# A change to a kernel

A Trainium2 kernel in Tile. Each change is traced through the code before it is run; then its result is given, and at the end why.

## The inputs

From the reference program:

~~~python
D_MODEL = 1024
BATCH = 1
SEQ = 256
DEPTH = 2
HEAD_DIM = 64
ROPE_THETA = 10000.0
SWA_HEADS = 16
SWA_KV_HEADS = 4
SWA_WINDOW = 128
SWA_BLOCK = 128
SWA_Q = SWA_HEADS * HEAD_DIM
SWA_KV = SWA_KV_HEADS * HEAD_DIM
SWA_IN = SWA_Q + 2 * SWA_KV
NSA_HEADS = 16
NSA_KV_HEADS = 4
CMP_LEN = 32
CMP_STRIDE = 16
CMP_HIDDEN = 256
SEL_BLOCK = 64
SEL_TOPN = 16
NSA_WINDOW = 512
NSA_QCHUNK = 32
SEL_FORCE = 1e4
NSA_Q = NSA_HEADS * HEAD_DIM
NSA_KV = NSA_KV_HEADS * HEAD_DIM
NSA_IN = NSA_Q + 6 * NSA_KV + 3 * NSA_HEADS
D_FF = 3584
N_EXPERTS = 8
TOP_K = 2
DN_ALPHA = (2 * DEPTH) ** 0.25
DN_BETA = (8 * DEPTH) ** -0.25
LN_EPS = 1e-5
NEG_INF = -1e30
N_EVEN = (DEPTH + 1) // 2
N_ODD = DEPTH // 2
kernel_name = 'hybrid_swa_sink_nsa_moe_deepnorm'
~~~

The reference program's inputs, by name, type and shape:

~~~text
x: float32 [1, 256, 1024]
a_w_in: float32 [1, 1024, 1536]
a_w_out: float32 [1, 1024, 1024]
a_sinks: float32 [1, 16]
b_w_in: float32 [1, 1024, 2608]
b_w_out: float32 [1, 1024, 1024]
b_cmp_pos_k: float32 [1, 32, 64]
b_cmp_pos_v: float32 [1, 32, 64]
b_cmp_k_w1: float32 [1, 2048, 256]
b_cmp_k_w2: float32 [1, 256, 64]
b_cmp_v_w1: float32 [1, 2048, 256]
b_cmp_v_w2: float32 [1, 256, 64]
ffn_w_gate: float32 [1, 1024, 3584]
ffn_w_up: float32 [1, 1024, 3584]
ffn_w_down: float32 [1, 3584, 1024]
moe_router: float32 [1, 1024, 8]
moe_w_gate: float32 [1, 8, 1024, 3584]
moe_w_up: float32 [1, 8, 1024, 3584]
moe_w_down: float32 [1, 8, 3584, 1024]
ln_gain: float32 [2, 2, 1024]
ln_bias: float32 [2, 2, 1024]
~~~

## The kernel

This version passes the check below. Parts that the changes do not touch are left out, as marked.

~~~python
from contextlib import ExitStack
import numpy as np
import concourse.bass as bass
import concourse.tile as tile
from concourse import mybir
from concourse._compat import with_exitstack
F32 = mybir.dt.float32
F32R = mybir.dt.float32r
BF16 = mybir.dt.bfloat16
I32 = mybir.dt.int32
U32 = mybir.dt.uint32
AF = mybir.ActivationFunctionType
OP = mybir.AluOpType
AX = mybir.AxisListType
P = 128
S = 256
NT = S // P
D = 1024
KT = D // P
HD = 64
NH = 16
# ... lines 22 to 32 left out
SWA_IN = 1536
NSA_IN = 2608
SCALE = HD ** -0.5
ALPHA = 4 ** 0.25
EPS = 1e-5
NEG = -1e30
CAP = 128
RAW = 6
LIVE = 3
# ... lines 42 to 47 stand in the diff
    inv = f32(1.0) / (f32(10000.0) ** (np.arange(0, HD, 2, dtype=f32) / f32(HD)))
    ang = np.arange(S, dtype=f32)[:, None] * inv[None, :].astype(f32)
    cos, sin = np.cos(ang).astype(f32), np.sin(ang).astype(f32)
    rope = np.stack([np.concatenate([cos, cos], 1), np.concatenate([-sin, sin], 1)], 1)
    rope = np.concatenate([rope, rope * f32(SCALE)], 1)
    i, j = np.arange(P)[:, None], np.arange(P)[None, :]
    tri = np.where(j <= i, 0.0, NEG)
    upper = np.where(j > i, 0.0, NEG)
    masks = np.stack([np.concatenate([tri] * 4, 1),
                      np.concatenate([upper, tri] * 2, 1)], 1)
    eye = np.eye(P)
    before = (i < j) * 1.0
# ... lines 60 to 68 left out
def trunk(ctx: ExitStack, tc: tile.TileContext, a, out, dbg=None):
    nc = tc.nc
    dbg = dbg or {}
    PE, ACT, DVE, POOL, SP = nc.tensor, nc.scalar, nc.vector, nc.gpsimd, nc.sync
    const = ctx.enter_context(tc.tile_pool(name="const", bufs=1))
    act = ctx.enter_context(tc.tile_pool(name="act", bufs=1))
    wts = ctx.enter_context(tc.tile_pool(name="wts", bufs=1))
    psum = ctx.enter_context(tc.tile_pool(name="psum", bufs=8, space=bass.MemoryType.PSUM))
    def bank(dtype=F32):
        return psum.tile([P, 512], dtype, name="ps", tag="ps")
# ... lines 79 to 82 left out
    xs = [act.tile([P, D], F32, name=f"x{t}") for t in range(NT)]
    SP.dma_start(cf[:, :P], a["cf"][:, :P])
    SP.dma_start(xs[0], a["x"][0, :P, :])
    ident, iota1, iota8, mhalf, own = (
        cf[:, :P], cf[:, P:2 * P], cf[:, 2 * P:2 * P + NE], cf[:, 2 * P + NE:2 * P + NE + 1], cf[:, 2 * P + NE + 1:])
    identb, before, ones = cbf[:, :P], cbf[:, P:2 * P], cbf[:, 2 * P:3 * P]
    mask_tri, mask_band = (cbf[:, 3 * P + 512 * k:3 * P + 512 * (k + 1)] for k in range(2))
    def split(hi, lo, src):
        ACT.activation(hi, src, AF.Copy)
        DVE.tensor_tensor(lo, src, hi.bitcast(F32), op=OP.subtract)
    PART = 2048
    order, raws, ready = [], [], []
    state = {"loaded": 0, "ahead": RAW, "more": None, "there": 0, "grain": 1}
    def new_raw():
# ... lines 97 to 103 stand in the diff
        n = max(i for i in range(1, part // cols + 1) if kt % i == 0)
        for k0 in range(0, kt, n):
            order.append((src[k0 * P:(k0 + n) * P, :], n, cols, exact))
    def load():
        while state["loaded"] < len(order) and len(raws) < state["ahead"]:
            src, n, cols, exact = order[state["loaded"]]
            state["loaded"] += 1
            raw, there = new_raw()
            raw = raw[:, :n * cols].rearrange("p (k f) -> p k f", k=n)
            SP.dma_start(raw, src.rearrange("(k p) f -> p k f", p=P))
            raws.append((raw, exact, there))
    def feed():
        load()
        raw, exact, there = raws.pop(0)
        state["there"] -= there
        if exact:
            n, cols = raw.shape[1:]
            hi, lo = (wts.tile([P, PART], F32R, name=x, tag=x, bufs=LIVE)[:, :n * cols]
                      .rearrange("p (k f) -> p k f", k=n) for x in ("hi", "lo"))
            step = min(n, state["grain"])
            for k in range(0, n, step):
                split(hi[:, k:k + step, :], lo[:, k:k + step, :], raw[:, k:k + step, :])
            ready.append((hi, lo))
        else:
            ready.append((raw,))
        load()
    def take(count=1, spare=None):
        spare = max(0, LIVE - count) if spare is None else spare
        while (raws or state["loaded"] < len(order)) and len(ready) < count + spare:
            feed()
        parts = ready[:count]
        del ready[:count]
        return parts
    def mm3(ps, lhs, w, first, last):
        (xh, xl), (wh, wl) = lhs, w
        PE.matmul(ps, xh, wh, start=first, stop=False)
        PE.matmul(ps, xh, wl, start=False, stop=False)
        PE.matmul(ps, xl, wh, start=False, stop=last)
    def gemm(ps, T, part, k0, kt, cols=slice(None)):
        wh, wl = part
        for k in range(wh.shape[1]):
            mm3(ps, (T[0][:, k0 + k, :], T[1][:, k0 + k, :]), (wh[:, k, cols], wl[:, k, cols]),
                k0 + k == 0, k0 + k == kt - 1)
    def new_T():
        return tuple(act.tile([P, KT, P], F32R, name=n, tag=n, bufs=2) for n in ("Th", "Tl"))
    def transposed(src):
        T = new_T()
        for h in range(2):
            ps = bank().rearrange("p (k t) -> p k t", k=4)
            for k in range(4):
                PE.transpose(ps[:, k, :], src[:, (4 * h + k) * P:(4 * h + k + 1) * P], ident)
            split(T[0][:, 4 * h:4 * h + 4, :], T[1][:, 4 * h:4 * h + 4, :], ps)
        return T
    class Lazy(dict):
        def __init__(self, make):
            super().__init__()
            self.make = make
# ... lines 161 to 167 stand in the diff
            Ts[0]
# ... lines 169 to 181 stand in the diff
        yield
    def after(n, g):
# ... lines 184 to 189 stand in the diff
                next(g, None)
        return side
    def together(*gens):
        gens = list(gens)
        while gens:
            gens = [g for g in gens if next(g, gens) is not gens]
    def together_gen(*gens):
        gens = list(gens)
        while gens:
            gens = [g for g in gens if next(g, gens) is not gens]
            yield
    def run(*gens):
        for g in gens:
            yield from g
    class Norm:
        def __init__(self, xs, i, j):
            self.xs = xs
            self.at = i, j
            self.st = [act.tile([P, 2, 6], F32, name="st", bufs=2) for _ in range(NT)]
        def load(self, gain, bias):
            i, j = self.at
            self.gain, self.bias = gain, bias
            for dst, src in ((gain, a["ln_gain"]), (bias, a["ln_bias"])):
                ACT.dma_start(dst, src[i, j:j + 1, :].to_broadcast([P, D]))
        def load_raw(self):
            gb = wts.tile([P, PART], F32, name="raw", tag="raw", bufs=RAW)
            self.load(gb[:, :D], gb[:, D:])
            return self
        def add(self, t, h, ps):
            s = slice(h * 512, (h + 1) * 512)
            DVE.scalar_tensor_tensor(self.xs[t][:, s], self.xs[t][:, s], ALPHA, ps, op0=OP.mult, op1=OP.add)
            self.stats(t, h)
        def stats(self, t, h):
            DVE.bn_stats(self.st[t][:, h, :], self.xs[t][:, h * 512:(h + 1) * 512])
        def moments(self, t):
            mv = act.tile([P, 4], F32, name="mv", bufs=2)
            DVE.bn_aggr(mv[:, 0:2], self.st[t])
            DVE.tensor_scalar_add(mv[:, 2:3], mv[:, 1:2], EPS)
            POOL.tensor_tensor(mv[:, 3:4], mv[:, 2:3], mhalf, op=OP.pow)
            return mv
        def apply(self, t):
            mv = self.moments(t)
            for h in range(2):
                s = slice(h * 512, (h + 1) * 512)
                v = self.xs[t][:, s]
                DVE.scalar_tensor_tensor(v, v, mv[:, 0:1], self.gain[:, s], op0=OP.subtract, op1=OP.mult)
                DVE.scalar_tensor_tensor(v, v, mv[:, 3:4], self.bias[:, s], op0=OP.mult, op1=OP.add)
        def close(self, t, Ts):
            if t == 1:
                Ts[0]
            self.apply(t)
    def out_half(oTs, norm, Ts):
        ps = [bank() for _ in range(NT)]
        parts = take(2, 1)
        for t in range(NT):
            for i, part in enumerate(parts):
                gemm(ps[t], oTs[t], part, i * KT // 2, KT)
            norm.add(t, 1, ps[t])
            norm.close(t, Ts)
    def keep(name, xs):
        if name in dbg:
            for t in range(NT):
                SP.dma_start(dbg[name][t * P:(t + 1) * P, :], xs[t])
    def rotate(pool, ps, t, n, scaled=0):
# ... lines 254 to 257 left out
        DVE.tensor_tensor(A, ps, tab(0, 0, HD), op=OP.mult)
        DVE.tensor_tensor(B[:, :, :H], ps[:, :, H:], tab(1, 0, H), op=OP.mult)
        DVE.tensor_tensor(B[:, :, H:], ps[:, :, :H], tab(1, H, HD), op=OP.mult)
        DVE.tensor_tensor(A, A, B, op=OP.add)
# ... lines 262 to 267 left out
    def queries(pool, dst, ps, t, gap=1):
        q = rotate(pool, ps.rearrange("p (h d) -> p h d", d=HD), t, 8, 1)
        qs = pool.tile([P, 8, 2, HD], F32R, name="qs", tag="p", bufs=PB)
        split(qs[:, :, 0, :], qs[:, :, 1, :], q)
        for _ in range(gap):
            yield
        for h in (0, 4):
            ACT.activation(dst[:, h:h + 4, :], four_T(qs[:, h:h + 4].bitcast(F32)), AF.Copy)
    def twice(k):
        return k.unsqueeze(2).to_broadcast([P, NKV, 2, HD])
    def keys(pool, hi, lo, ps, t):
# ... lines 279 to 281 left out
        yield
        ACT.activation(hi, four_T(kd[:, 0].bitcast(F32)), AF.Copy)
        ACT.activation(lo, four_T(kd[:, 1].bitcast(F32)), AF.Copy)
    def attention(units, done):
        units = list(units)
        n = len(units)
        for i in range(n + LAG + 1):
            for back in (1, LAG, 0, LAG + 1):
                if 0 <= i - back < n:
                    next(units[i - back], None)
                    if back == LAG + 1:
                        done(i - back)
            yield
    def out_first(oTs, norm):
        ps, cur = [], []
        def add(j):
            if j == 0:
                ps.extend(bank() for _ in range(NT))
            if j % 4 == 0:
                cur[:] = take(1, 1 + j // 4)
            wh, wl = cur[0]
            for t in range(NT):
                mm3(ps[t], (oTs[t][0][:, j, :], oTs[t][1][:, j, :]), (wh[:, j % 4, :], wl[:, j % 4, :]),
                    j == 0, j == KT - 1)
                if j == KT - 1:
                    norm.add(t, 0, ps[t])
        return add
    def pairs(units, oTs, norm):
        add = out_first(oTs, norm)
        every, ends = [], {}
        for j in range(KT):
            every += units(j)
            ends[len(every) - 1] = j
        def done(i):
            if ends.get(i, 0) > 0:
                add(ends[i] - 1)
        yield from attention(every, done)
        add(KT - 1)
    wa, wo = a["a_w_in"][0], a["a_w_out"][0]
    plan(wa[:, 1024:1536], part=PART // 2)
    for c in (0, 512):
        plan(wa[:, c:c + 512])
    for h in range(2):
        plan(wo[:, h * 512:(h + 1) * 512])
    def plan_swiglu(w):
        back = None
        for wg, wu, wd in w:
            for c in range(NFC):
                f = slice(c * FC, (c + 1) * FC)
                plan(wg[:, f])
                plan(wu[:, f])
                if back is not None:
                    plan(back)
                back = wd[f, :]
        plan(back)
    plan_swiglu([(a["ffn_w_gate"][0], a["ffn_w_up"][0], a["ffn_w_down"][0])])
    wb, wo = a["b_w_in"][0], a["b_w_out"][0]
# ... lines 339 to 353 stand in the diff
                 for e in range(dbg.get("experts", NE))])
    Ts = Lazy(lambda t: transposed(xs[t]))
    state["ahead"] = 2
    load()
    SP.dma_start(xs[1], a["x"][0, P:, :])
    state["ahead"] = RAW
    load()
    SP.dma_start(cf[:, P:], a["cf"][:, P:])
    SP.dma_start(cbf, a["cbf"])
# ... lines 363 to 366 left out
    with tc.tile_pool(name="swa", bufs=1) as pool:
# ... lines 368 to 370 left out
        qT = [pool.tile([P, NH, P], F32R, name=f"qT{t}") for t in range(NT)]
        def keys_values(ps, t):
            ps = ps.rearrange("p (h d) -> p h d", d=HD)
            ts = slice(t * P, (t + 1) * P)
            ACT.activation(v[:, t], ps[:, NKV:, :], AF.Copy)
            yield from keys(pool, kT[:, 0, :, ts], kT[:, 1, :, ts], ps[:, :NKV, :], t)
        def unit(t, j):
            g, nk = j // 2, (t + 1) * P
            hs = slice(2 * j, 2 * j + 2)
            mx = pool.tile([P, 6, 2], F32, name="mx", bufs=6)
            p = pool.tile([P, 2, S], F32, name="p", tag="p2", bufs=5)[:, :, :nk]
            ps = bank()[:, :2 * nk]
            s = ps.rearrange("p (h k) -> p h k", h=2)
            PE.matmul(ps, identb, (mask_band if t else mask_tri)[:, :2 * nk], start=True, stop=False,
                      skip_group_check=True)
            for i in range(2):
                for part in range(2):
                    PE.matmul(s[:, i, :], qT[t][:, 2 * j + i, :], kT[:, part, g, :nk], start=False,
                              stop=i == 1 and part == 1, skip_group_check=True)
# ... lines 390 to 393 left out
            yield
            DVE.tensor_tensor(mx[:, 2, :], mx[:, 1, :], nsink[:, 0, hs], op=OP.add)
            ACT.activation(mx[:, 3, :], mx[:, 2, :], AF.Exp)
            DVE.tensor_tensor(mx[:, 5, :], mx[:, 3, :], mx[:, 4, :], op=OP.add)
# ... lines 398 to 400 left out
            yield
            pb = bank()[:, :2 * nk]
            for k in range(t + 1):
                for i in range(2):
                    n = 2 * k + i
                    PE.transpose(pb[:, n * P:(n + 1) * P], p[:, i, k * P:(k + 1) * P], ident)
            pt = pool.tile([P, 2 * S], F32, name="pt", tag="pt", bufs=PT)[:, :2 * nk]
            ACT.activation(pt, pb, AF.Copy)
            yield
            po = bank()
            for k in range(t + 1):
                for i in range(2):
                    n = 2 * k + i
                    PE.matmul(po[i * HD:(i + 1) * HD, :P], v[:, k, g, :], pt[:, n * P:(n + 1) * P],
# ... lines 415 to 417 left out
        for _ in project(Ts, 512, ps_kv, 4):
            pass
        together(*weave(project(Ts, 512, ps_q[0]), run(*(keys_values(ps_kv[t], t) for t in range(NT)))))
        oTs = Lazy(lambda t: new_T())
        norm = Norm(xs, 0, 0).load_raw()
        att = pairs(lambda j: [unit(0, j), unit(1, j)], oTs, norm)
        rest = weave(project(Ts, 512, ps_q[1]),
                     run(*(queries(pool, qT[t][:, 0:8, :], ps_q[0][t], t) for t in range(NT))), after(2, att))
        together(*rest, *(after(t, queries(pool, qT[t][:, 8:16, :], ps_q[1][t], t, 3)) for t in range(NT)))
    Ts = Lazy(lambda t: transposed(xs[t]))
    out_half(oTs, norm, Ts)
    keep("x1", xs)
    def swiglu(pool, jobs, n, hbufs):
        def gate_up(ps, Ts, whole):
            if whole:
                parts = take(2)
                for t in range(n):
                    for i, part in enumerate(parts):
                        gemm(ps[t], Ts[t], part, i * KT // 2, KT)
            else:
                for i in range(2):
                    part, = take()
                    for t in range(n):
                        gemm(ps[t], Ts[t], part, i * KT // 2, KT)
        def down(c, hTs, ys, last, between=None):
            def add(t, i, part):
                for k in range(2):
                    for o in range(2):
                        mm3(ys[t][o], (hTs[t][0][:, 2 * i + k, :], hTs[t][1][:, 2 * i + k, :]),
                            (part[0][:, k, o * 512:(o + 1) * 512], part[1][:, k, o * 512:(o + 1) * 512]),
                            c == 0 and i + k == 0, c == NFC - 1 and i + k == 2)
            if last is None:
                for i in range(2):
                    part, = take()
                    for t in range(n):
                        add(t, i, part)
                    if i == 0 and between:
                        between()
            else:
                if between:
                    between()
                parts = take(2)
# ... lines 460 to 472 stand in the diff
                    ACT.activation(h, gs[t], AF.Silu)
                    hs.append(h)
                us = [bank() for _ in range(n)]
                gate_up(us, Ts, False)
                for t in range(n):
                    DVE.tensor_tensor(hs[t], hs[t], us[t], op=OP.mult)
                hTs = []
                def turn():
                    for t in range(n):
                        ps = bank().rearrange("p (k t) -> p k t", k=4)
                        for k in range(4):
                            PE.transpose(ps[:, k, :], hs[t][:, k * P:(k + 1) * P], ident)
                        hT = [pool.tile([P, 4, P], F32R, name=x, tag=x, bufs=hbufs) for x in ("hTh", "hTl")]
                        split(hT[0], hT[1], ps)
                        hTs.append(hT)
                if back:
                    back(turn)
                else:
                    turn()
                if ys is None:
                    ys = [[bank() for _ in range(2)] for _ in range(n)]
                follow(c)
# ... lines 495 to 500 stand in the diff
        def add_ffn(t, ys):
            for o in range(2):
                norm.add(t, o, ys[o])
            norm.close(t, Tb)
        swiglu(pool, [(Ts, lambda c: None, add_ffn)], NT, 2 * NT)
    Ts = Tb
    keep("x2", xs)
    rt = const.tile([P, KT, NE], F32, name="rt")
    gbT = const.tile([P, 2, KT], F32, name="gbT")
# ... lines 510 to 515 left out
    with tc.tile_pool(name="nsa", bufs=1) as pool:
# ... lines 517 to 529 left out
        qT = [pool.tile([P, NH, P], F32R, name=f"qT{t}") for t in range(NT)]
        kcc = pool.tile([P, NKV, 2, CP], F32R, name="kcc")
        vcc = pool.tile([P, 2, 4, 2, HD], F32, name="vcc")
        cT = [pool.tile([P, NKV, S], F32, name="cT", tag="p", bufs=PB) for _ in range(2)]
        def blocks_in(ps, t):
            ps = ps.rearrange("p (h d) -> p h d", d=HD)
            ds = []
            for k in range(2):
                src = rotate(pool, ps[:, :NKV, :], t, NKV) if k == 0 else ps[:, NKV:, :]
                d = pool.tile([P, NKV, 2, HD], F32, name="d", tag="pt", bufs=PT)
                ACT.activation(d, twice(src), AF.Copy)
                ds.append(d)
            yield
            for k in range(2):
                (ACT.copy if k else DVE.tensor_copy)(cT[k][:, :, t * P:(t + 1) * P], four_T(ds[k]))
        def compress():
            C = NKV * CP
            pb = bank()
            for k in range(2):
                PE.transpose(pb[:, k * 16:(k + 1) * 16], posn[:, k, :], ident[:16, :16])
            DVE.tensor_copy(posT, pb[:, :32].rearrange("p (a b) -> p a b", a=2))
            hc = bank().rearrange("p (k h) -> p k h", k=2)[:C]
            Xs = []
            for k in range(2):
                X = pool.tile([P, CMP_LEN // 2, NKV, CP], F32, name="X", tag="p", bufs=PB)
                POOL.memset(X[:, CMP_LEN // 4:, :, NCMP:], 0.0)
                for s in range(2):
                    rows = slice(s * HD, (s + 1) * HD)
                    for hf in range(2):
                        n, ls = CP - hf, slice(hf * 8, (hf + 1) * 8)
                        src = cT[k][rows].rearrange("p g (c l) -> p g l c", l=CMP_STRIDE)[:, :, s::2, hf:]
                        DVE.tensor_tensor(
                            X[rows, ls, :, :n].rearrange("p l g c -> p g l c"), src[:, :, :, :n],
                            posT[rows, k, ls].unsqueeze(1).unsqueeze(3).to_broadcast([HD, NKV, 8, n]), op=OP.add)
# ... lines 564 to 607 left out
        def selected(ps, t):
            ps = ps.rearrange("p (h d) -> p h d", d=HD)
            ts = slice(t * P, (t + 1) * P)
            ACT.activation(v[:, t, 0], ps[:, NKV:, :], AF.Copy)
            yield from keys(pool, kT[:, 0, :, 0, ts], kT[:, 1, :, 0, ts], ps[:, :NKV, :], t)
        def window(ps, t):
            ts = slice(t * P, (t + 1) * P)
            ACT.activation(v[:, t, 1].rearrange("p g d -> p (g d)")[:, :24], ps[:, 256:], AF.Copy)
            yield from keys(pool, kT[:, 0, :, 1, ts], kT[:, 1, :, 1, ts],
                            ps[:, :256].rearrange("p (h d) -> p h d", d=HD), t)
        def window_gates(ps, t):
            ACT.activation(v[:, t, 1].rearrange("p g d -> p (g d)")[:, 24:], ps[:, :232], AF.Copy)
            gt = gate[:, t].rearrange("p h b -> p (h b)")
            DVE.tensor_scalar_max(gt, ps[:, 232:], -80.0)
            ACT.activation(gt, gt, AF.Exp, scale=-1.0)
            DVE.tensor_scalar_add(gt, gt, 1.0)
            DVE.reciprocal(gt, gt)
            yield
        pcT = pool.tile([P, NT, 2, P], F32, name="pcT")
        def compressed(u):
            hs = slice(8 * u, 8 * u + 8)
            ps = bank().rearrange("p (t h a c) -> p t h a c", t=NT, h=8, c=CP)
            for t in range(NT):
                for i in range(8):
                    PE.matmul(ps[:, t, i].rearrange("p a c -> p (a c)"), qT[t][:, 8 * u + i, :],
                              kcc[:, 2 * u + i // G].rearrange("p a c -> p (a c)"), start=True, stop=True)
            pc = pool.tile([P, NT, 8, CP], F32, name="pc", bufs=1)
            sm = pool.tile([P, 3, NT, 8], F32, name="sm", bufs=1)
            def over(k):
                return cmask[:, :, k, :].unsqueeze(2).to_broadcast([P, NT, 8, CP])
            def per_head(x):
                return x.unsqueeze(3).to_broadcast([P, NT, 8, CP])
            DVE.tensor_tensor(pc, ps[:, :, :, 0, :], over(0), op=OP.add)
            DVE.tensor_tensor(pc, pc, ps[:, :, :, 1, :], op=OP.add)
            DVE.tensor_reduce(sm[:, 0], pc, axis=AX.X, op=OP.max)
            DVE.tensor_tensor(pc, pc, per_head(sm[:, 0]), op=OP.subtract)
            ACT.activation(pc, pc, AF.Exp)
            yield
            DVE.tensor_tensor(pc, pc, over(1), op=OP.mult)
            DVE.tensor_reduce(sm[:, 1], pc, axis=AX.X, op=OP.add)
            DVE.tensor_scalar_max(sm[:, 1], sm[:, 1], 1e-30)
            DVE.reciprocal(sm[:, 1], sm[:, 1])
            DVE.tensor_tensor(sm[:, 2], sm[:, 1], gate[:, :, hs, 0], op=OP.mult)
            DVE.tensor_tensor(pc, pc, per_head(sm[:, 2]), op=OP.mult)
            yield
            yield
            pb = bank()[:, :NT * P].rearrange("p (t q) -> p t q", t=NT)
            for t in range(NT):
                PE.transpose(pb[:, t, :], pc[:, t].rearrange("p h c -> p (h c)"), ident)
            ACT.activation(pcT[:, :, u, :], pb, AF.Copy)
        sums = {}
        def unit(t, j, heads):
            g, nk, n = j // 2, (t + 1) * P, len(heads)
            hs = slice(2 * j + heads[0], 2 * j + heads[0] + n)
            mx = pool.tile([P, 3, 2, 2], F32, name="mx", bufs=6)[:, :, :n, :]
            p = pool.tile([P, 512], F32, name="p", tag="pt", bufs=PT).rearrange("p (h b k) -> p h b k", h=n, b=2)
            ps = bank()
# ... lines 665 to 667 left out
            if t == 0:
                PE.matmul(*mask, start=True, stop=False, skip_group_check=True)
            for i, h in enumerate(heads):
                for part in range(2):
                    PE.matmul(s[:, i], qT[t][:, 2 * j + h, :], kT[:, part, g, :, :nk],
                              start=t > 0 and part == 0, stop=t == 0 and i + part == n, skip_group_check=True)
            if t > 0:
                PE.matmul(*mask, start=False, stop=True, skip_group_check=True)
# ... lines 676 to 680 left out
            yield
# ... lines 682 to 686 left out
            yield
            steps = [(i, br, k) for k in range(t + 1) for br in range(2) for i in range(n)]
            pb = bank()
            for m, (i, br, k) in enumerate(steps):
                PE.transpose(pb[:, m * P:(m + 1) * P], p[:, i, br, k * P:(k + 1) * P], ident)
            pt = pool.tile([P, 512], F32, name="pt", tag="pt", bufs=PT)
            ACT.activation(pt, pb, AF.Copy)
            yield
            if heads[0] == 0:
                sums[t, j] = bank()[:, :P]
            po = sums[t, j]
            for m, (i, br, k) in enumerate(steps):
                h = heads[i]
                PE.matmul(po[h * HD:(h + 1) * HD, :], v[:, k, br, g, :], pt[:, m * P:(m + 1) * P],
                          start=k + br == 0, stop=False, skip_group_check=True)
            if heads[-1] == 1:
# ... lines 703 to 728 stand in the diff
    gate = moe.tile([P, NT, 2, NE], F32, name="gate")
    idx = moe.tile([P, NT, 8], U32, name="idx")
    asg = moe.tile([P, NT, NE], F32, name="asg")
    asb = moe.tile([P, NT, NE], BF16, name="asb")
    x3p = [moe.tile([P, 3, D], BF16, name=f"x3p{t}") for t in range(NT)]
    zs, yTs, logits = {}, {}, {}
    def centre(t, mv):
        zs[t] = act.tile([P, D], F32, name="z", tag="Th", bufs=2)
        for h in range(2):
            s = slice(h * 512, (h + 1) * 512)
            DVE.tensor_scalar(zs[t][:, s], xs[t][:, s], mv[:, 0:1], mv[:, 3:4], op0=OP.subtract, op1=OP.mult)
    def turn(t):
        yT = yTs[t] = act.tile([P, KT, P], F32, name="yT", tag="Tl", bufs=2)
        for h in range(2):
            ps = bank().rearrange("p (k t) -> p k t", k=4)
            for k in range(4):
                PE.transpose(ps[:, k, :], zs[t][:, (4 * h + k) * P:(4 * h + k + 1) * P], ident)
            for k in range(4):
                i = 4 * h + k
                if t and h:
                    DVE.tensor_scalar(yT[:, i, :], ps[:, k, :], gbT[:, 0, i:i + 1], gbT[:, 1, i:i + 1],
                                      op0=OP.mult, op1=OP.add)
# ... lines 751 to 753 left out
    def router(t):
        logits[t] = bank()[:, :NE]
        for k in range(KT):
            PE.matmul(logits[t], yTs[t][:, k, :], rt[:, k, :], start=k == 0, stop=k == KT - 1)
    def top2(t):
# ... lines 759 to 762 left out
        DVE.tensor_tensor(asb[:, t], hot[:, t, 0], hot[:, t, 1], op=OP.add)
        DVE.tensor_tensor(asg[:, t], hot[:, t, 0], hot[:, t, 1], op=OP.add)
    def place(t):
        ps = bank()[:, :NE]
        for k in range(t):
            PE.matmul(ps, ones, asb[:, k, :], start=k == 0, stop=False)
        PE.matmul(ps, before, asb[:, t, :], start=t == 0, stop=True)
        DVE.scalar_tensor_tensor(slot[:, t], ps, 1.0, asg[:, t], op0=OP.add, op1=OP.mult)
    def share(t):
# ... lines 772 to 776 left out
        DVE.tensor_tensor(r, e, f, op=OP.mult)
        g, rest = gate[:, t, 0], gate[:, t, 1]
        DVE.tensor_scalar(g, hot[:, t, 0], f, None, op0=OP.mult)
        DVE.scalar_tensor_tensor(g, hot[:, t, 1], r, g, op0=OP.mult, op1=OP.add)
        DVE.tensor_copy(gates[:, t, :, 0], g)
        DVE.tensor_tensor(rest, g, gates[:, t, :, 0], op=OP.subtract)
        DVE.tensor_copy(gates[:, t, :, 1], rest)
        DVE.tensor_tensor(gates[:, t, :, 2], rest, gates[:, t, :, 1], op=OP.subtract)
    def natural(t):
        for h in range(2):
            s = slice(h * 512, (h + 1) * 512)
            for x, y, op in ((zs[t], norm.gain, OP.mult), (xs[t], norm.bias, OP.add)):
                (POOL if t > h else DVE).tensor_tensor(xs[t][:, s], x[:, s], y[:, s], op=op)
            ACT.activation(x3p[t][:, 0, s], xs[t][:, s], AF.Copy)
    def rest(t, h, k):
        s = slice(h * 512, (h + 1) * 512)
        if k == 0:
            DVE.tensor_tensor(zs[t][:, s], xs[t][:, s], x3p[t][:, 0, s], op=OP.subtract)
# ... lines 795 to 797 left out
    class Expert:
# ... lines 799 to 801 left out
        def cover(self):
            for h in range(2):
                self.banks[h] = bank()
                PE.matmul(self.banks[h], zeros, cbf[:, :512], start=True, stop=False, skip_group_check=True)
        def gather(self):
            pick = moe.tile([P, NT, CAP], BF16, name="pick", bufs=2)
# ... lines 808 to 810 left out
            def product(ps, h, k, part, t, **how):
                f = slice((4 * h + k) * P, (4 * h + k + 1) * P)
                PE.matmul(ps[:, k * P:(k + 1) * P], x3p[t][:, part, f], pick[:, t, :], **how)
            choose(0)
            if self.banks:
                yield
                for h in range(2):
                    for part in range(3):
                        for k in range(4):
                            product(self.banks[h], h, k, part, 0, start=False, stop=False, skip_group_check=True)
                    if h == 0:
                        yield
            choose(1)
            if self.banks:
                yield
            for h in range(2):
                if self.banks:
                    ps = self.banks[h]
                    for part in range(3):
                        for k in range(4):
                            product(ps, h, k, part, 1, start=False, stop=part == 2, skip_group_check=True)
                else:
                    ps = bank()
                    for k in range(4):
                        for part in range(3):
                            for t in range(NT):
                                product(ps, h, k, part, t, start=part + t == 0, stop=part + t == 3)
                split(*(x[:, 4 * h:4 * h + 4, :] for x in self.T), ps.rearrange("p (k s) -> p k s", k=4))
                yield
# ... lines 840 to 845 stand in the diff
            self.back = moe.tile([P, NT, P], F32R, name="back", bufs=2)
            ACT.activation(self.back, ps[:, :NT * P].rearrange("p (t q) -> p t q", t=NT), AF.Copy)
            ps = bank()
            for t in range(NT):
                PE.matmul(ps[:, :3], pick[:, t, :], self.gate(t), start=t == 0, stop=t == NT - 1)
            self.share = moe.tile([P, 1], F32, name="share", bufs=2)
            DVE.tensor_reduce(self.share, ps[:, :3], axis=AX.X, op=OP.add)
        def combine(self, _, ys):
            yh, yl = (act.tile([P, D], F32R, name=x, tag=x, bufs=2) for x in ("Th", "Tl"))
            for o, y in enumerate(ys):
# ... lines 856 to 868 stand in the diff
        def __init__(self, e, steps):
            self.e, self.steps = e, steps
        def __getitem__(self, t):
            next(self.steps, None)
            return self.e.T
        def finish(self):
            for _ in self.steps:
                pass
# ... lines 877 to 882 stand in the diff
        norm.add(0, 1, ps[0])
        centre(0, norm.moments(0))
        gemm(ps[1], oTs[1], parts[0], 0, KT)
        gemm(ps[1], oTs[1], [x[:, :2] for x in parts[1]], 4, KT)
        turn(0)
        gemm(ps[1], oTs[1], [x[:, 2:] for x in parts[1]], 6, KT)
        natural(0)
        experts[0].cover()
        router(0)
        norm.add(1, 1, ps[1])
        mv = norm.moments(1)
        rest(0, 0, 0)
        centre(1, mv)
        rest(0, 1, 0)
# ... lines 897 to 899 left out
        next(coming[0].steps)
        rest(0, 0, 1)
        rest(0, 1, 1)
        natural(1)
        router(1)
        next(coming[0].steps)
        rest(1, 0, 0)
        rest(1, 1, 0)
        top2(1)
        place(1)
        next(coming[0].steps)
        rest(1, 0, 1)
        rest(1, 1, 1)
        feed()
        next(coming[0].steps)
        next(coming[0].steps)
# ... lines 916 to 921 stand in the diff
    acc = xs
    ps = bank()
    for t in range(NT):
        PE.matmul(ps[:, :NE], ones, asb[:, t, :], start=t == 0, stop=t == NT - 1)
    most = moe.tile([P, 1], F32, name="most")
    count = moe.tile([P, 1], I32, name="count")
    DVE.tensor_reduce(most, ps[:, :NE], axis=AX.X, op=OP.max)
    DVE.tensor_copy(count, most)
    norm = Norm(xs, 1, 1)
    def job(e):
        def follow(c):
            if e + c == 0:
                for t in range(NT):
                    ACT.activation(acc[t], xs[t], AF.Copy, scale=ALPHA)
                state["grain"] = GRAIN
# ... lines 937 to 944 stand in the diff
    if dbg.get("over", True):
        over = nc.values_load(count[0:1, :], min_val=0, max_val=S)
        with tc.If(over > CAP):
            DVE.tensor_scalar_add(slot, slot, -float(CAP))
            with tc.For_i(0, NE, 1) as e:
                own_e = moe.tile([P, NT, 1], F32, name="own_e")
                own_g = moe.tile([P, NT, 1, 3], BF16, name="own_g")
                DVE.tensor_copy(own_e, slot[:, :, bass.ds(e, 1)])
                DVE.tensor_copy(own_g, gates[:, :, bass.ds(e, 1), :])
                x = Expert(lambda t: own_e[:, t, :], lambda t: own_g[:, t, 0, :])
                for _ in x.gather():
                    pass
                del order[:], raws[:], ready[:]
                state.update(loaded=0)
                plan_swiglu([tuple(a[w][0, bass.ds(e, 1)].rearrange("a r c -> (a r) c")
                                   for w in ("moe_w_gate", "moe_w_up", "moe_w_down"))])
                swiglu(moe, [(Lazy(lambda t: x.T), lambda c: None, x.combine)], 1, 2)
    for t in range(NT):
        for h in range(2):
            norm.stats(t, h)
        norm.apply(t)
        SP.dma_start(out[0, t * P:(t + 1) * P, :], acc[t])
# ... lines 967 to 969 left out
def kernel(**inputs):
    import concourse.bacc as _bacc
    from concourse.bass_utils import run_bass_kernel_spmd as _run
    nc = _bacc.Bacc("TRN2", target_bir_lowering=False, num_devices=1)
    given = {n: np.ascontiguousarray(inputs[n]) for n in _INS}
    given.update(constants())
    arrays, aps = {}, {}
    for n, v in given.items():
        arrays[f"in_{n}"] = v
        aps[n] = nc.dram_tensor(f"in_{n}", v.shape, mybir.dt.from_np(v.dtype), kind="ExternalInput").ap()
    out = nc.dram_tensor("out_0", (1, S, D), F32, kind="ExternalOutput").ap()
# ... lines 981 to 984 left out
~~~

## The check

Each version is built for the chip and then run in the instruction-level simulator with its race detector on. The run must end, and the outputs must be finite and agree with the reference within bounds. A version can fail by a data race, a semaphore race, a deadlock, NaN or inf, wrong values, a read of memory that it has not written, or a refusal by the build. The simulator fills memory that was never written with NaN and refuses most reads of bytes that still belong to an earlier tile. Tile gives a tile its slot at its first write; tiles of one tag take their slots in the order in which the code first writes them, while other ready work may be reordered; a deadlock over slots is found when the kernel is built. The race detector takes semaphore waits and drains, with what follows from them, as order. Queue order serves between TensorE's matmuls and transposes, except in the row-tile case below; on another engine it does not order a compute instruction's write after an earlier compute instruction's read, whatever the distance. It also counts as data races, when nothing orders them, two engines on one PSUM bank and 32-partition quadrant, reads included; two matmuls from different row tiles of one tiling mode into one bank and quadrant; and two Pool instructions in which different Q7 cores both read or both write the same 16 partitions, the cores being counted from each operand's start partition. A wait on an engine's compute instruction covers its earlier compute instructions. Most reads of SBUF or PSUM bytes last written under another tensor's name are refused, padding included.

## Change 1, to the kernel above

~~~diff
--- before.py
+++ after.py
@@ -42,6 +42,17 @@
 MORE = 6
 LAG = 3
 GRAIN = 8
+AFTER = 2
+EVERY = 3
+COMP1 = 4
+W0 = 9
+W1 = 13
+C0 = 6
+C1 = 14
+CT = 9
+D1 = 1
+GAP = 2
+ORD = (0, 1)
 def constants():
     import ml_dtypes
     f32, bf16 = np.float32, ml_dtypes.bfloat16
@@ -97,7 +108,7 @@
         pool, n = state["more"] or (None, 0)
         if state["there"] < n:
             state["there"] += 1
-            return pool.tile([P, PART], F32, name="more", tag="more", bufs=n), 1
+            return pool.tile([P, PART], F32, name="more", tag="more", bufs=MORE), 1
         return wts.tile([P, PART], F32, name="raw", tag="raw", bufs=RAW), 0
     def plan(src, exact=True, part=PART):
         kt, cols = src.shape[0] // P, src.shape[1]
@@ -161,7 +172,11 @@
         def __missing__(self, t):
             self[t] = self.make(t)
             return self[t]
-    def project(Ts, width, outs, whole=0):
+    def project(Ts, width, outs, whole=0, fine=False):
+        def add(t, part, k0):
+            for k in range(0, part[0].shape[1], 1 if fine else KT):
+                gemm(outs[t], Ts[t], [x[:, k:k + 1] for x in part] if fine else part, k0 + k, KT)
+                yield
         outs.update({t: bank()[:, :width] for t in range(NT)})
         k0 = 0
         if whole:
@@ -169,13 +184,11 @@
             parts = take(whole)
             for t in range(NT):
                 for i, part in enumerate(parts):
-                    gemm(outs[t], Ts[t], part, i * KT // whole, KT)
-                    yield
+                    yield from add(t, part, i * KT // whole)
         while not whole and k0 < KT:
             part, = take()
             for t in range(NT):
-                gemm(outs[t], Ts[t], part, k0, KT)
-                yield
+                yield from add(t, part, k0)
             k0 += part[0].shape[1]
     def one(g):
         next(g, None)
@@ -184,6 +197,19 @@
         for _ in range(n):
             yield
         yield from g
+    def every(n, g):
+        while True:
+            for _ in range(n - 1):
+                yield
+            if next(g, g) is g:
+                return
+            yield
+    def timed(*what):
+        for k in range(max(k for k, _ in what) + 1):
+            for step, g in what:
+                if step == k:
+                    next(g, None)
+            yield
     def weave(main, *side):
         for _ in main:
             for g in side:
@@ -339,15 +365,13 @@
     KC, VC, KS, VS, KW, VW, GL = (1024 + 256 * k for k in range(7))
     w1s = [a[w][0, q * 1024:(q + 1) * 1024, :] for w in ("b_cmp_k_w1", "b_cmp_v_w1") for q in range(2)]
     plan(wb[:, KC:KC + 512])
+    plan(wb[:, :512])
     plan(wb[:, KS:KS + 512])
-    plan(wb[:, KW:KW + 280])
-    plan(w1s[0], False)
-    plan(w1s[1], False)
-    plan(wb[:, KW + 280:KW + 560])
-    plan(w1s[2], False)
-    plan(w1s[3], False)
-    for c in (0, 512):
-        plan(wb[:, c:c + 512])
+    for w in w1s:
+        plan(w, False)
+    for c in (KW, KW + 280):
+        plan(wb[:, c:c + 280])
+    plan(wb[:, 512:1024])
     for h in range(2):
         plan(wo[:, h * 512:(h + 1) * 512])
     plan_swiglu([(a["moe_w_gate"][0, e], a["moe_w_up"][0, e], a["moe_w_down"][0, e])
@@ -460,13 +484,18 @@
                 for t in range(n):
                     for i, part in enumerate(parts):
                         add(t, i, part)
-                    last(t, ys[t])
-        back = None
+                    late.append(last(t, ys[t]))
+        def finish():
+            for f in late:
+                f and f()
+            del late[:]
+        back, late = None, []
         for job, (Ts, follow, last) in enumerate(jobs):
             ys = None
             for c in range(NFC):
                 gs = [bank() for _ in range(n)]
                 gate_up(gs, Ts, c == 0)
+                finish()
                 hs = []
                 for t in range(n):
                     h = pool.tile([P, FC], F32, name="h", bufs=n + 1)
@@ -495,6 +524,7 @@
                 back = (lambda between=None, c=c, hTs=hTs, ys=ys, last=last:
                         down(c, hTs, ys, last if c == NFC - 1 else None, between))
         back()
+        finish()
     with tc.tile_pool(name="ffn", bufs=1) as pool:
         norm = Norm(xs, 0, 1).load_raw()
         Tb = Lazy(lambda t: transposed(xs[t]))
@@ -703,26 +733,38 @@
                 PE.matmul(po, vcc[:, j // 4, j % 4].rearrange("p e d -> p (e d)"), pcT[:, t, j // 4, :], start=False,
                           stop=True, skip_group_check=True)
                 split(oTs[t][0][:, j, :], oTs[t][1][:, j, :], po)
-        ps = [{} for _ in range(6)]
-        for _ in project(Ts, 512, ps[0], 2):
+        kc, q0, ks, kw, gs, q1 = ({} for _ in range(6))
+        for _ in project(Ts, 512, kc, 2):
             pass
         comp = compress()
-        together(*weave(project(Ts, 512, ps[1]), run(*(blocks_in(ps[0][t], t) for t in range(NT)), one(comp))))
-        together(*weave(project(Ts, 280, ps[2]), run(one(comp), *(selected(ps[1][t], t) for t in range(NT)))))
+        together(*weave(project(Ts, 512, q0), run(*(blocks_in(kc[t], t) for t in range(NT)), one(comp))))
+        together(*weave(project(Ts, 512, ks),
+                        run(one(comp), *(queries(pool, qT[t][:, 0:8, :], q0[t], t) for t in range(NT)))))
+        sel = [selected(ks[t], t) for t in range(NT)]
+        for g in sel:
+            next(g)
         next(comp)
-        together(*weave(project(Ts, 280, ps[3]), run(*(window(ps[2][t], t) for t in range(NT)))))
+        together(*sel)
         next(comp)
-        together(*weave(project(Ts, 512, ps[4]), run(one(comp), *(window_gates(ps[3][t], t) for t in range(NT)), one(comp))))
+        together(*weave(project(Ts, 280, kw), one(comp)))
+        win = [window(kw[t], t) for t in range(NT)]
+        together(*weave(project(Ts, 280, gs, fine=True),
+                        timed((0, win[0]), (1, win[1]), (W0, win[0]), (W1, win[1]), (C0, comp), (C1, comp))))
         oTs = Lazy(lambda t: new_T())
-        norm = Norm(xs, 1, 0).load_raw()
+        norm = Norm(xs, 1, 0)
         att = pairs(lambda j: [unit(1, j, (0,)), unit(1, j, (1,)), unit(0, j, (0, 1))], oTs, norm)
-        rest = weave(project(Ts, 512, ps[5]),
-                     run(one(comp), *(queries(pool, qT[t][:, 0:8, :], ps[4][t], t) for t in range(NT))), after(3, att))
-        together(compressed(0), *rest,
-                 *(after(t, queries(pool, qT[t][:, 8:16, :], ps[5][t], t, 3)) for t in range(NT)),
-                 after(7, compressed(1)))
+        cmp0 = compressed(0)
+        rest = weave(project(Ts, 512, q1, fine=True),
+                     timed((0, cmp0), *((1, window_gates(gs[t], t)) for t in range(NT)), (2, cmp0), (3, cmp0),
+                           (CT, cmp0)),
+                     after(AFTER, every(EVERY, att)))
+        together(*rest, *(after(D1 * t, queries(pool, qT[t][:, 8:16, :], q1[t], t, GAP)) for t in ORD), att,
+                 after(COMP1, compressed(1)))
     moe = ctx.enter_context(tc.tile_pool(name="moe", bufs=1))
-    state.update(more=(moe, MORE), ahead=RAW + MORE)
+    def load_more():
+        gb = moe.tile([P, PART], F32, name="more", tag="more", bufs=MORE)
+        norm.load(gb[:, :D], gb[:, D:])
+    load_more()
     top, hot, w2t, slot = (moe.tile([P, NT] + n, F32, name=name) for name, n in (
         ("top", [8]), ("hot", [2, NE]), ("w2t", [4]), ("slot", [NE])))
     gates = moe.tile([P, NT, NE, 3], BF16, name="gates")
@@ -840,6 +882,7 @@
             if self.banks:
                 yield
                 yield
+                yield
             ps = bank(BF16)
             for t in range(NT):
                 PE.transpose(ps[:, t * P:(t + 1) * P], pick[:, t, :], identb)
@@ -856,13 +899,15 @@
                 s = slice(o * 512, (o + 1) * 512)
                 ACT.activation(yh[:, s], y, AF.Identity, scale=self.share)
                 DVE.scalar_tensor_tensor(yl[:, s], y, self.share, yh[:, s].bitcast(F32), op0=OP.mult, op1=OP.subtract)
-            for o in range(2):
-                s = slice(o * 512, (o + 1) * 512)
-                for t in range(NT):
-                    ps = bank()
-                    PE.matmul(ps, self.back[:, t, :], yh[:, s], start=True, stop=False)
-                    PE.matmul(ps, self.back[:, t, :], yl[:, s], start=False, stop=True)
-                    DVE.tensor_tensor(acc[t][:, s], acc[t][:, s], ps, op=OP.add)
+            def add():
+                for o in range(2):
+                    s = slice(o * 512, (o + 1) * 512)
+                    for t in range(NT):
+                        ps = bank()
+                        PE.matmul(ps, self.back[:, t, :], yh[:, s], start=True, stop=False)
+                        PE.matmul(ps, self.back[:, t, :], yl[:, s], start=False, stop=True)
+                        DVE.tensor_tensor(acc[t][:, s], acc[t][:, s], ps, op=OP.add)
+            return add
     experts = [Expert(lambda t, e=e: slot[:, t, e:e + 1], lambda t, e=e: gates[:, t, e, :])
                for e in range(dbg.get("experts", NE))]
     class Coming:
@@ -877,6 +922,8 @@
     coming = [Coming(x, x.gather()) for x in experts]
     ps = [bank() for _ in range(NT)]
     parts = take(2, 1)
+    state.update(more=(moe, MORE - 1), ahead=RAW + MORE - 1)
+    load()
     for i, part in enumerate(parts):
         gemm(ps[0], oTs[0], part, i * KT // 2, KT)
     with tc.manual_schedule(engines={PE.engine, DVE.engine, POOL.engine, ACT.engine}):
@@ -916,6 +963,7 @@
         feed()
         for t in range(NT):
             share(t)
+    state.update(more=(moe, MORE), ahead=RAW + MORE)
     keep("x3", xs)
     if dbg.get("stop") == "x3":
         return
@@ -937,8 +985,7 @@
             if c == NFC - 2 and e + 1 < len(experts):
                 coming[e + 1].finish()
             if c == NFC - 1 and e + 1 == len(experts):
-                gb = moe.tile([P, PART], F32, name="more", tag="more", bufs=MORE)
-                norm.load(gb[:, :D], gb[:, D:])
+                load_more()
                 state["more"] = None
         return coming[e], follow, experts[e].combine
     swiglu(moe, [job(e) for e in range(len(experts))], 1, 2)
~~~

### Trace

1. The hunks, in order.
- Constants `AFTER` to `ORD`: step counts for the new interleave.
- `new_raw`: tag `more` declared with `bufs=MORE`.
- `project`: `fine` yields once per k-tile.
- `every`, `timed`: new drivers.
- Plan order: KC, queries 0:512, KS, four `w1s`, KW, KW+280, queries 512:1024. Tags `raw`, `hi`, `lo`.
- `swiglu`: `late` and `finish` defer the combine matmuls. Tags `ps`, `Th`, `Tl`, and `acc`.
- NSA driver reordered. Tags `ps`, `p`, `pt`, tiles `qT`, `kT`, `v`, `gate`, `pcT`.
- `load_more` replaces `load_raw` for norm (1,0). Tag `more`.
- One extra `yield` in `gather`; `combine` returns `add`.
- `state["more"]` is 5, later 6.

2. `project` shapes. With `fine`, `[x[:, k:k + 1] for x in part]` is [P,1,cols], and `gemm` gets `k0 + k`, so start falls on k-tile 0 and stop on 7. Without `fine`, `range(0, n, 8)` runs once.
- 512 columns: n = 4, two parts, 4 yields plain, 16 fine.
- 280 columns: 2048//280 = 7, n = 4, also 4 plain and 16 fine.

3. Does the take order match the plan? Takes between projects come from `compress`, whose lines 564 to 607 are left out. The old driver fixes its steps by position:
- Steps 1 and 2 precede the first take of the KW project, so they take no `w1` part.
- Step 3 sits between KW and KW+280, where `w1s[0]`, `w1s[1]` are planned.
- Step 4 sits before the queries, where `w1s[2]`, `w1s[3]` are planned.
- Steps 5, 6 and 7 follow.

New: step 1 on the fourth yield of `q0` (each `blocks_in` yields once, `one` fills the rest), step 2 on the first yield of `ks`, then two `next(comp)` after `ks` has taken both parts and before `kw`. That is the four `w1s` in planned position. Step 5 runs in `kw`, steps 6 and 7 at `C0` = 6 and `C1` = 14. Seven steps in both versions, and the orders agree.

4. `timed` in `gs` runs k = 0..14 inside 16 yields. `win[0]` gets 0 and 9, `win[1]` gets 1 and 13. Each `window` has the single yield of `keys`, so two calls complete it. `kT` branch 1 is written by k = 13 and `kcc`, `vcc` by k = 14, before `compressed(0)` starts.

5. The `q1` weave, yields k = 0..15.
- `cmp0` has three yields and gets k = 0, 2, 3, 9: four calls, the last writing `pcT[:, :, 0, :]`.
- `gate` is written by `window_gates` at k = 1 and read by `gate[:, :, hs, 0]` at k = 2.
- `after(2, every(3, att))` calls `att` at k = 4, 7, 10, 13: attention steps i = 0..3.
- Unit u runs stage 1 at i = u, stage 2 at u+1, stage 3 at u+3, stage 4 at u+4.
- The first read of `pcT` is stage 4 of unit 1 (`heads[-1] == 1`), at i = 5, after k = 9. The tail of `v` branch 1 is written at k = 1 and read from i = 4.

6. The final `together`, rounds r = 1, 2, ... The exhausted `timed` drops out. `every` resumes after its `yield`, idles twice and calls `att` at r = 3, 6, ...; the bare `att` runs every round. So r = 1 gives i = 4, r = 2 gives i = 5, r = 3 gives 6 and 7, r = 4..6 give 8, 9, 10, 11, and r = 7 gives 12.
- `qT[0][:, 8:16]` is finished at r = 3 (two yields, third call) and `qT[1]` at r = 4. Unit 12 (j = 4) reads `qT[1]` at r = 7.
- `compressed(1)` runs r = 5..8, reading `qT` at 5 and writing `pcT` at 8. Unit 13 reads it at i = 17, round 11.

Every read follows its write. A second caller of an exhausted `att` simply ends.

7. Do eight banks suffice? Slots are taken at first write in code order, so each count asks whether a held bank needs a reader that depends on a later bank.
- `ks` phase: `ks` twice, `q0` twice, one `four_T`: 5.
- `gs` phase: `kw` banks are released by `window` at k = 0 and 1; `gs` twice, `four_T`, and the hidden compress banks.
- `q1` weave: `gs` twice until k = 1, `q1` twice, the `cmp0` bank: 5. At i = 3: `q1` twice, `pb` of unit 0, a new score bank: about 4.
- r = 1: `q1[0]` is released by `rotate`; `sums[1,0]` is added.
- The two `out_first` banks open at `add(0)`, on `done(5)` at i = 9, round 5, after both `q1` banks are read at r = 1 and 2. Held then: 2 out banks, up to 2 `sums`, up to 2 score banks, one `pb`, and the `compressed(1)` bank whose readers follow at once. That is 8 at most, and short-lived banks release with no later bank needed.

8. Tags `p` and `pt`: `PB`, `PT` and the tag of `rotate` and `kd` are in lines left out, so no exact count can be formed. What is visible for `p`:
- `cT` twice is read out by the `X` build in steps 1 and 2, before `queries` begins in `ks`.
- `Xs` stay live until steps 3 and 4. Alongside are one `qs` with its rotate temporaries, then two `kd` held across `next(comp)`.
- In the old order, `Xs` coexisted with one `kd` at a time, and step 1 held `cT` twice with one `X`.
- The new overlap is two `X`, one `kd`, then a second `rotate` and `kd`: larger by one tile if `kd` shares the tag.

This stays an open risk of a slot cycle; the printed lines do not show one. At r = 2 two `qs` are live, as in the old final `together`.

9. Tag `more`, 6 slots. `load_more` writes `gb` first, after the `nsa` pool closes; `gain` and `bias` are first read in `natural(0)`. `norm.add(t, 0, ...)` inside attention uses only `xs` and `st`. Then `new_raw` hands out at most 5 queued tiles, since `there < 5`. When `feed` pops one, `there` falls and a new tile waits for that split, which comes earlier in code and does not need SP. The limit rises to 6 after `natural(1)` has read `gb`. All declarations use `bufs=6`.
`ahead` = 11 is 6 `raw` plus 5 `more`, and `load_raw` no longer holds a `raw` slot in NSA.

10. Deferred combine. `back(turn)` of expert e runs during c = 0 of expert e+1, after its gate and up matmuls. `combine` writes `yh`, `yl` in `Th`, `Tl` (2 slots each). `add` runs at `finish()` in c = 1. Live meanwhile: `T` of e+1 and `yh` of e, 2 slots. The gather of e+2 runs at `follow(NFC - 2)`, c = 5 given 3584/512 = 7 chunks, well after c = 1. `back` and `share` (bufs 2) hold e and e+1.
- For e = 0, `acc` is scaled at `follow(0)`, before any `add`.
- The last expert's `add` runs at the trailing `finish()`, also inside `For_i`.
- `add_ffn` returns None, skipped by `f and f()`.
- Banks at `finish`: `gs` 1, one `ps` at a time.

11. The extra `yield` in `gather`. With banks the yields are: 1, 1, 1, 2, then 3, so 8. Five visible `next(coming[0].steps)` calls end on the second split, so `T` is complete. `Ts[t]` then adds two calls for gate c = 0, two for up c = 0, giving calls 6 to 9. Call 9 passes yield 8 and writes `back` and `share`, after `share(t)` wrote `gates`. Fourteen more chunks of calls would finish it in any case before `combine`.

12. No new operand or dtype appears, and space shrinks or holds. Plan order, generator counts and read-after-write order all close. The open points are slot pressure on tag `p` (step 8) and banks near round 5 (step 7), each of which would show as a build deadlock. The riskiest new read is `gate[:, :, hs, 0]` in `cmp0`, closed by `(1, window_gates(gs[t], t))` preceding `(2, cmp0)`. The forecast is a pass.

Verdict before the run: it passes the check (chance of passing: 70 in 100).

### Result

The version passed the check.

## Why change 1 passed

A near version read memory that it had not written, or went out of bounds:

~~~text
RuntimeError: Attempt to read data for sbuf tensor qT1_2926 (id: 331) accessed memory that's potentially conflicting with
  - rot_527 (line 273, id: 79)
~~~

From that version to this one (the hunks that bear on the fault; 10 others are left out):

~~~diff
--- before.py
+++ after.py
@@ -44,7 +44,14 @@
 GRAIN = 8
 AFTER = 2
-EVERY = 2
+EVERY = 3
 COMP1 = 4
-W0, W1, C0, C1, CT = 9, 13, 6, 14, 9
+W0 = 9
+W1 = 13
+C0 = 6
+C1 = 14
+CT = 9
+D1 = 1
+GAP = 2
+ORD = (0, 1)
 def constants():
     import ml_dtypes
@@ -746,8 +759,11 @@
                            (CT, cmp0)),
                      after(AFTER, every(EVERY, att)))
-        together(*rest, att, *(after(t, queries(pool, qT[t][:, 8:16, :], q1[t], t, 3)) for t in range(NT)),
+        together(*rest, *(after(D1 * t, queries(pool, qT[t][:, 8:16, :], q1[t], t, GAP)) for t in ORD), att,
                  after(COMP1, compressed(1)))
     moe = ctx.enter_context(tc.tile_pool(name="moe", bufs=1))
-    state.update(more=(moe, MORE), ahead=RAW + MORE)
+    def load_more():
+        gb = moe.tile([P, PART], F32, name="more", tag="more", bufs=MORE)
+        norm.load(gb[:, :D], gb[:, D:])
+    load_more()
     top, hot, w2t, slot = (moe.tile([P, NT] + n, F32, name=name) for name, n in (
         ("top", [8]), ("hot", [2, NE]), ("w2t", [4]), ("slot", [NE])))
~~~

The place in question is the read of `qT[1][:, 8:16]`. Unit 12, `unit(1, 4, (0,))`, reads `qT[t][:, 2 * j + h, :]` at head 8 on attention step i = 12. The code must trace the write from `queries` before that step, because Tile orders a read only after writes traced earlier. The rule comes from the code and the message.

In the near version `EVERY = 2` calls `att` at k = 3, 5, ..., 15 of the weave, giving i = 0..6. In `together(*rest, att, ...)` the resumed `every` adds a call at rounds 2, 4 and 6, so the rounds give 7; 8, 9; 10; 11, 12. Step 12 falls in round 4. With gap 3, `qT[0]` is written in round 4 and `qT[1]`, delayed by `after(1, ...)`, in round 5. The matmul read heads not yet written, whose bytes still belonged to a `rotate` tile: `qT1_2926` against `rot_527`. On a chip this would likely give stale scores (not run).

Here `EVERY = 3` gives only i = 0..3 in the weave, and step 12 falls in round 7. `GAP = 2` writes `qT[1]` in round 4, three rounds earlier. The simulator pass settles nothing about the chip.

The trace in hindsight. The forecast was right. Step 6 decided it: `qT[1]` written at r = 4, step 12 at r = 7, both recounted as correct. Its rounds in between are false: `every` spends its two idle yields at k = 14 and 15, so it calls `att` at r = 1, 4 and 7, not at r = 3 and 6. The rounds give 4, 5; 6; 7; 8, 9; 10; 11; 12, 13. Step i = 17 falls in round 10, not 11, still after `pcT` is written at r = 8, and i = 9 of step 7 falls in round 4, not 5. Step 3 has two harmless slips: the first step of `compress` runs on the third yield of `q0`, not the fourth, and in the old driver the second step ran after the first take of the KW project, between its two parts.

Step 11 counts the five visible calls correctly: three yields precede the splits, so call 5 ends on the second split's yield. It is false in "Fourteen more chunks": `NFC` is 7, so six chunks remain.

Step 12 named `gate` as riskiest; the near run points to `qT`. Steps 3, 7 and 8 rested on left-out lines (`compress`, `PB`, `PT`). The result settles the slot doubts on `p` and on the banks: no build deadlock.

To carry over. When a change retimes interleaved generators, count round by round, including any wrapper such as `every` that still calls the same generator, the step at which each consumer first reads a slice. Check that the producer's write is traced before it, in an earlier round or earlier in the same round.
